# A change to a kernel

A Trainium2 kernel in Tile for eight cores. Each change is traced through the code before it is run; then its result is given, and at the end why.

## The inputs

From the reference program:

~~~python
D_MODEL = 1024
BATCH = 1
SEQ = 1024
DEPTH = 2
DIFF_HEADS = 4
DIFF_QK_DIM = 32
DIFF_V_DIM = 2 * DIFF_QK_DIM
ATTN_BLOCK = 128
DIL_HEADS = 6
DIL_HEAD_DIM = 64
DIL_PATTERNS = ((128, 1), (512, 4), (2048, 16))
DIL_BLOCK = 128
SSD_HEADS = 6
SSD_HEAD_DIM = 64
SSD_GROUPS = 2
SSD_HEADS_PER_GROUP = SSD_HEADS // SSD_GROUPS
SSD_STATE = 128
SSD_CONV = 4
SSD_CHUNK = 128
SSD_INNER = SSD_HEADS * SSD_HEAD_DIM
SSD_XBC = SSD_INNER + 2 * SSD_GROUPS * SSD_STATE
DIFF_WIDTH = DIFF_HEADS * DIFF_V_DIM
DIL_WIDTH = DIL_HEADS * DIL_HEAD_DIM
MIX_WIDTH = DIFF_WIDTH + DIL_WIDTH + SSD_INNER
IN_SIZES = (DIFF_HEADS * 2 * DIFF_QK_DIM, DIFF_HEADS * 2 * DIFF_QK_DIM, DIFF_WIDTH,
            DIL_WIDTH, DIL_WIDTH, DIL_WIDTH,
            SSD_INNER, SSD_XBC, SSD_HEADS)
IN_WIDTH = sum(IN_SIZES)
IN_OFFSETS = tuple(sum(IN_SIZES[:i + 1]) for i in range(len(IN_SIZES) - 1))
D_FF = 2816
FFN_CONV = 3
ROPE_THETA = 10000.0
NORM_EPS = 1e-6
~~~

The reference program's inputs, by name, type and shape, before any split over the cores:

~~~text
x: bfloat16 [1, 1024, 1024]
pre_mix_norm: bfloat16 [2, 1024]
w_in: bfloat16 [2, 1024, 3206]
diff_lambda: bfloat16 [2, 4, 32]
diff_head_norm: bfloat16 [2, 64]
ssd_conv_w: bfloat16 [2, 4, 896]
ssd_conv_b: bfloat16 [2, 896]
ssd_dt_bias: bfloat16 [2, 6]
ssd_A_log: bfloat16 [2, 6]
ssd_D: bfloat16 [2, 6]
ssd_norm: bfloat16 [2, 384]
w_out: bfloat16 [2, 1024, 1024]
post_mix_norm: bfloat16 [2, 1024]
pre_ffn_norm: bfloat16 [2, 1024]
ffn_up: bfloat16 [2, 1024, 5632]
ffn_conv_w: bfloat16 [2, 3, 5632]
ffn_conv_b: bfloat16 [2, 5632]
ffn_down: bfloat16 [2, 2816, 1024]
post_ffn_norm: bfloat16 [2, 1024]
~~~

## The kernel

This version passes the check below. Parts that the changes do not touch are left out, as marked.

~~~python
import math
from contextlib import ExitStack
import numpy as np
import ml_dtypes
import concourse.bass as bass
from concourse import mybir
from concourse.libnrt import PhysicalAddress, get_dma_mask_from_physical, logical_to_physical_core_id
BF = mybir.dt.bfloat16
HF = mybir.dt.float16
F32 = mybir.dt.float32
A = mybir.AluOpType
F = mybir.ActivationFunctionType
# ... lines 13 to 16 left out
S = 1024
# ... lines 18 to 26 left out
def _tables():
    r = np.arange(128)
    pos = np.arange(S, dtype=np.float64)
    tabs = np.zeros((2, 128, 2, S))
# ... lines 31 to 50 left out
    j = np.arange(S)
    maskq = np.zeros((2, 128, S))
# ... lines 53 to 69 left out
def kernel(tc, ins, outs):
# ... lines 71 to 76 left out
    def dbg(name, ap):
        if DBG is not None:
            DBG(tc, name, ap)
    def after(inst, *prev, info=SYNC):
        for p_ in prev:
            tc.add_manual_dep(inst.ins, p_.ins.name, info, reason="order")
    class Tables:
        cur = None
        load = None
        used = []
    def table(name):
        i = nc.scalar.preload_act_table_set(name)
        after(i, *Tables.used, info=NOSYNC)
        if Tables.load is not None:
            after(i, Tables.load, info=NOSYNC)
        Tables.load, Tables.used = i, []
    def act(out, in_, func, **kw):
        i = nc.scalar.activation(out, in_, func, **kw)
        if func in (F.Exp, F.Ln, F.Silu):
            after(i, Tables.load, info=NOSYNC)
            Tables.used.append(i)
        return i
    EXPSET, SILUSET = "natural_log_exp_and_others", "silu_and_others"
    with ExitStack() as es:
        cp = es.enter_context(tc.tile_pool(name="cp", bufs=1))
        wp = es.enter_context(tc.tile_pool(name="wp", bufs=1))
        hpool = es.enter_context(tc.tile_pool(name="hp", bufs=1))
        sp = es.enter_context(tc.tile_pool(name="sp", bufs=2))
        psum = {}
        nphase = [0]
        def phase(nb):
# ... lines 108 to 112 left out
            psum["b"] = st.enter_context(tc.tile_pool(name=f"pb{i_}", bufs=nb, space=PSUM, reuse_waits="tile"))
            psum["s"] = st.enter_context(tc.tile_pool(name=f"ps{i_}", bufs=8 - 2 * nb, space=PSUM, reuse_waits="tile"))
        phase(2)
        def warm(n, width=128):
            pw = small([128, width])
            for _ in range(n):
                nc.tensor.matmul(pw[:], lhsT=ident, rhs=ident[:, 0:width], start=True, stop=True)
        def big(shape=(128, 1024), dt=F32):
            return psum["b"].tile(list(shape), dt, tag="big", name="big")
        def small(shape, dt=F32):
            return psum["s"].tile(list(shape), dt, tag="sm", name="sm")
        def lnexp(ss, n, cols, tag):
            ln = sp.tile([128, cols], F32, name=f"ln_{tag}")
            act(ln[:], ss, F.Ln, bias=eps[:], scale=1.0 / n)
            rs = sp.tile([128, cols], F32, name=f"rs_{tag}")
            act(rs[:], ln[:], F.Exp, scale=-0.5)
            return rs
        xin = cp.tile([128, D], BF, name="xin")
        nc.sync.dma_start(out=xin[:], in_=ins["x"][0])
        grow = cp.tile([128, 128], BF, name="grow")
        nc.vector.memset(grow[:], 0.0)
        table(EXPSET)
        eye = cp.tile([128, 128], HF, name="eye")
        nc.scalar.dma_start(out=eye[:], in_=T["eye"][:])
        ident = eye[:]
        sq = cp.tile([128, 2, 128], BF, name="sq")
        nc.scalar.dma_start(out=sq[:], in_=T["sq"][:])
        causT, identb = (sq[:, i, :] for i in range(2))
        crow = cp.tile([128, 128], BF, name="crow")
        nc.vector.memset(crow[:], 0.0)
# ... lines 143 to 148 stand in the diff
        nc.vector.memset(one[:], 1.0)
        gpt = small([128, 32], BF)
        nc.tensor.transpose(gpt[:], grow[0:32, :], identb[0:32, 0:32])
        gT = cp.tile([128, 32], F32, name="gT")
        nc.vector.tensor_copy(gT[:], gpt[:])
        W = [dict(), dict()]
        def load_qkv(l, which, *gate):
            if "qkv" not in W[l]:
                W[l]["qkv"] = wp.tile([128, 8, 3, 2, 64], BF, name="wqkv")
            w = W[l]["qkv"]
            src = ins["w_in"][l]
# ... lines 160 to 166 left out
        def load_ssd(l, *gate):
            w = wp.tile([128, 8, 1286], BF, name="wssd")
            for c0, c1 in ((384, 1286), (0, 384)):
                after(nc.sync.dma_start(out=w[:, :, c0:c1], in_=ins["w_in"][l][:, 1920 + c0:1920 + c1].rearrange("(k p) c -> p k c", p=128)), *gate)
            W[l]["ssd"] = w
        def load_out(l, *gate):
            w = wp.tile([128, 8, 1024], BF, name="wout")
            for h in range(2):
                after(nc.sync.dma_start(out=w[:, 4 * h:4 * h + 4, :], in_=ins["w_out"][l, 512 * h:512 * h + 512].rearrange("(k p) c -> p k c", p=128)), *gate)
            W[l]["out"] = w
        def load_up(l, *gate):
            w = wp.tile([128, 8, 2, FC], BF, name="wup")
            for gv in range(2):
                o = nc.sync.snap(pid * FC + gv * DFF)
                after(nc.sync.dma_start(out=w[:, :, gv, :], in_=ins["ffn_up"][l][:, bass.ds(o, FC)].rearrange("(k p) c -> p k c", p=128)), *gate)
            W[l]["up"] = w
        def load_down(l, fp, *gate):
            w = fp.tile([128, 8, 3, 1024], BF, name="wdown")
            for j in range(3):
                n = FT[j]
                after(nc.sync.dma_start(out=w[:n, :, j, :], in_=ins["ffn_down"][l].rearrange("(r c) d -> c r d", r=8)[j * 128:j * 128 + n]), *gate)
            W[l]["down"] = w
        load_qkv(0, (0, 1))
        x = cp.tile([128, D], F32, name="x")
        xb = cp.tile([128, D], BF, name="xin")
        def sumsq(src_halves, tag):
            ss = sp.tile([128, 2], F32, name=f"ss_{tag}")
            for h, s_ in enumerate(src_halves):
                jk = sp.tile([128, 512], BF, name="junk")
                nc.scalar.activation(jk[:], s_, F.Square, accum_out=ss[:, h:h + 1])
# ... lines 197 to 200 left out
        def make_h(ss, goff, xsrc):
            rs = lnexp(ss[:], D, 1, "h")
            xn = sp.tile([128, D], HF, name="xnorm", bufs=1)
            hts = []
            tiles = [hpool.tile([128, 8, 2, 128], HF, name=f"HT{i}") for i in range(4)]
            with tc.collective(replica_groups=GROUPS, shared_outs=[t[:] for t in tiles], sems=4) as cc:
                incs = []
                for h in range(2):
                    c = slice(512 * h, 512 * h + 512)
                    nc.vector.tensor_scalar(xn[:, c], xsrc[:, c], rs[:], None, op0=A.mult)
                    pt = small([128, 4, 128], HF)
                    for k in range(4):
                        nc.tensor.transpose(pt[:, k, :], xn[:, (4 * h + k) * 128:(4 * h + k + 1) * 128], ident)
                    ht = hpool.tile([128, 4, 128], HF, name=f"hT{h}")
                    last_h[0] = nc.vector.tensor_mul(ht[:], pt[:], gT[:, goff + 4 * h:goff + 4 * h + 4].unsqueeze(2).broadcast_to([128, 4, 128]))
                    hts.append(ht)
                    for i in (2 * h, 2 * h + 1):
                        incs.append(cc.remote_dma_broadcast_einops(
                            tiles[i][:].rearrange("p r k t -> p r (k t)"),
                            ht[:, 2 * (i % 2):2 * (i % 2) + 2, :].rearrange("p k t -> p (k t)"),
                            remote_sem=cc.sems[i], repeat="R p f -> S p R f"))
# ... lines 222 to 225 left out
        def allgather(pool, src, n, name, dt=BF):
            t = pool.tile([128, 8, n], dt, name=name)
            with tc.collective(replica_groups=GROUPS, shared_outs=[t[:]], sems=1) as cc:
                inc = cc.remote_dma_broadcast_einops(t[:], src, remote_sem=cc.sems[0], repeat="R p f -> S p R f")
# ... lines 230 to 232 left out
        def post_norm(pm, gain, last=False):
# ... lines 234 to 236 left out
            for h in range(2):
                jk = sp.tile([128, 512], BF, name="junk")
                nc.scalar.activation(jk[:], pm[h][:], F.Square, accum_out=ss[:, h:h + 1])
# ... lines 240 to 244 left out
            for h in range(2):
# ... lines 246 to 248 left out
                if not last:
                    jk = sp.tile([128, 512], BF, name="junk")
                    nc.scalar.activation(jk[:], x[:, c], F.Square, accum_out=ss[:, h:h + 1])
# ... lines 252 to 259 left out
        h0 = last_h[0]
        gate0 = [h0]
        def load(dst, src, *gate):
            after(nc.sync.dma_start(out=dst, in_=src), *(gate or gate0))
        qsc = cp.tile([128, 1], F32, name="qsc")
        load(qsc[:], T["qsc"][bass.ds(typ, 1)].rearrange("o p b -> (o p) b"))
        perm = cp.tile([128, 128], HF, name="perm")
        load(perm[:], T["perm"][bass.ds(typ, 1)].rearrange("o p b -> (o p) b"))
        load_qkv(0, (2,), h0)
        tabs = cp.tile([128, 2, S], HF, name="tabs")
        load(tabs[:], T["tabs"][bass.ds(typ, 1)].rearrange("o p a b -> (o p) a b"))
# ... lines 271 to 287 stand in the diff
            load(t[:], ap.partition_broadcast(128))
            return t
        P = [dict(), dict()]
        def load_params(l):
            p = P[l]
            p["dtb"] = bcast(f"dtb{l}", ins["ssd_dt_bias"][l], 6)
            p["al"] = bcast(f"alog{l}", ins["ssd_A_log"][l], 6)
            p["D"] = bcast(f"ssdD{l}", ins["ssd_D"][l], 6)
            p["ssdn"] = bcast(f"ssdn{l}", ins["ssd_norm"][l], 384)
            p["dh"] = bcast(f"dhn{l}", ins["diff_head_norm"][l], 64)
            p["lm"] = bcast(f"lam{l}", ins["diff_lambda"][l].rearrange("a b -> (a b)"), 128)
        def load_norms(l):
            p = P[l]
            p["pmn"] = bcast(f"pmn{l}", ins["post_mix_norm"][l], D)
            p["pfn"] = bcast(f"pfn{l}", ins["post_ffn_norm"][l], D)
            fr = p["fr"] = cp.tile([4, 2, FC], BF, name=f"frow{l}")
            for gv in range(2):
                o = nc.sync.snap(pid * FC + gv * DFF)
                load(fr[0:3, gv, :], ins["ffn_conv_w"][l][:, bass.ds(o, FC)])
                load(fr[3:4, gv, :], ins["ffn_conv_b"][l:l + 1, bass.ds(o, FC)])
        def derive_mix(l):
            p = P[l]
            li = 0.8 - 0.6 * math.exp(-0.3 * l)
            lp = cp.tile([128, 2, 32], F32, name=f"lp{l}")
            lv = p["lm"][:].rearrange("p (a b c) -> p a b c", a=2, b=2)
            nc.vector.tensor_mul(lp[:], lv[:, :, 0, :], lv[:, :, 1, :])
            ls = cp.tile([128, 2], F32, name=f"ls{l}")
            nc.vector.reduce_sum(ls[:], lp[:], axis=X)
            p["dhn"] = cp.tile([128, 64], F32, name=f"dhg{l}")
            nc.vector.tensor_scalar_mul(p["dhn"][:], p["dh"][:], 1.0 - li)
            ea = cp.tile([128, 6], F32, name=f"ea{l}")
            le = cp.tile([128, 2], F32, name=f"le{l}")
            p["A"] = cp.tile([128, 6], F32, name=f"A{l}")
            p["nlam"] = cp.tile([128, 1], F32, name=f"nlam{l}")
            def exps():
                act(ea[:], p["al"][:], F.Exp)
                act(le[:], ls[:], F.Exp)
# ... lines 325 to 330 left out
        def derive_ffn(l):
            p = P[l]
            fr = p["fr"]
            pt = small([128, 6, 4], BF)
            t = cp.tile([128, 6, 4], F32, name=f"fT{l}")
            for gv in range(2):
                for j in range(3):
                    n = FT[j]
                    nc.tensor.transpose(pt[:n, 3 * gv + j, :], fr[:, gv, 128 * j:128 * j + n], identb[0:4, 0:4])
# ... lines 340 to 343 left out
        diags = [None, None]
        def make_diags(l, *gate):
            dg = cp.tile([128, 4, 7, 128], HF, name="cdiag")
            for m in range(7):
                w4 = cT[:, 28 * l + m:28 * l + 28:7]
                i_ = nc.gpsimd.tensor_mul(dg[:, :, m, :], ident.unsqueeze(1).broadcast_to([128, 4, 128]), w4.unsqueeze(2).broadcast_to([128, 4, 128]))
                after(i_, *gate)
            diags[l] = dg
        make_diags(0)
        load_params(0)
        for l in range(2):
# ... lines 355 to 357 left out
            else:
                hts, HT, trig_h = make_h(ss, 8, x)
                warm(5)
# ... lines 361 to 363 left out
            mp = mxs.enter_context(tc.tile_pool(name=f"mx{l}", bufs=1, reuse_waits="tile"))
            order = tc.manual_schedule(engines={mybir.EngineType.PE, mybir.EngineType.Activation, mybir.EngineType.DVE})
            order.__enter__()
            wq, wssd = w["qkv"], w["ssd"]
            raw = [mp.tile([128, S], HF, name=f"PT{i}", bufs=2)[:] for i in range(2)]
            qk = [mp.tile([128, S], HF, name=f"qk{i}") for i in range(2)]
            QT, KT = qk
            pqk = []
            mneg = mp.tile([128, 8, 2], F32, name="mneg")
            den = mp.tile([128, 8, 2], F32, name="den")
            osrc = mp.tile([128, 8, 128], HF, name="osrc")
            V = mp.tile([128, 8, 128], HF, name="V")
# ... lines 376 to 383 stand in the diff
                cs = slice(512 * c, 512 * c + 512)
                nc.scalar.activation(raw[0][:, cs], pq[:, 0, :], F.Copy, scale=qsc[:])
                nc.scalar.activation(raw[1][:, cs], pq[:, 1, :], F.Copy)
            def rope(c):
                cs = slice(512 * c, 512 * c + 512)
                for i in range(2):
                    pw = small([128, 512])
                    nc.tensor.matmul(pw[:], lhsT=perm[:], rhs=raw[i][:, cs], start=True, stop=True)
                    t1 = mp.tile([128, 512], HF, name="ropet1", bufs=2)
                    nc.vector.tensor_mul(t1[:], raw[i][:, cs], tabs[:, 0, cs])
                    t2 = mp.tile([128, 512], HF, name="ropet2", bufs=2)
                    nc.vector.tensor_mul(t2[:], pw[:], tabs[:, 1, cs])
                    nc.vector.tensor_add(qk[i][:, cs], t1[:], t2[:])
            def proj_v(t0, t1, pv=None, c0=None):
                if pv is None:
                    pv, c0 = small([128, 4, 128]), t0
                for t in range(t0, t1):
                    for k in range(8):
                        nc.tensor.matmul(pv[:, t - c0, :], lhsT=HT[k // 2][:, t, k % 2, :], rhs=wq[:, k, 2].rearrange("p a b -> p (a b)"), start=(k == 0), stop=(k == 7))
                return pv, c0
            def evac_v(pv, c0):
                nc.scalar.activation(V[:, c0:c0 + 4, :], pv[:], F.Copy)
# ... lines 406 to 423 stand in the diff
                sc, pss = Sc[qb]
                nc.vector.tensor_tensor_reduce(out=sc[:, a, :n], in0=pss[a][:, :n], in1=maskq[:, (7 - qb) * 128:], scale=-1.0, scalar=-NEG, op0=A.add, op1=A.min, accum_out=mneg[:, qb, a:a + 1])
            def score(qb):
                score_mm(qb)
                score_max(qb, 0)
                score_max(qb, 1)
# ... lines 430 to 436 stand in the diff
            def trans(qb):
                pq = Pq.pop(qb)
                nb = qb + 1
# ... lines 440 to 446 stand in the diff
                        PTs[qb].append(PT[:, a])
                    nc.scalar.activation(PT[:], pt[:], F.Copy)
                    return
                for a in range(2):
                    pt = small([128, nb, 128], HF)
                    PT = mp.tile([128, nb, 128], HF, name=f"PT{a}", bufs=2)
                    for kb in range(nb):
                        nc.tensor.transpose(pt[:, kb, :], pq[:, a, kb * 128:kb * 128 + 128], ident)
                    if a == 0:
                        nc.scalar.activation(PT[:], pt[:], F.Copy)
                    else:
                        nc.vector.tensor_copy(PT[:], pt[:])
                    PTs[qb].append(PT[:])
            def av(qb):
                PT = PTs.pop(qb)
                rd = sp.tile([128, 2, 1], F32, name="rden")
                nc.vector.reciprocal(rd[:], den[:, qb, :].unsqueeze(2))
                po = small([128, 2, 64])
                for a in range(2):
                    for kb in range(qb + 1):
                        nc.tensor.matmul(po[:, a, :], lhsT=PT[a][:, kb, :], rhs=V[:, kb, 64 * a:64 * a + 64], start=(kb == 0), stop=(kb == qb))
                nc.vector.tensor_mul(osrc[:, qb, :].rearrange("p (a d) -> p a d", a=2), po[:], rd[:].broadcast_to([128, 2, 64]))
            def mt(shape, dt_, name):
                return mp.tile(list(shape), dt_, name=name)
            xs = mt([128, 7, 132], HF, "xs")
            siz = mt([128, 384], HF, "siz")
            dtx = mt([128, 6], F32, "dtx")
            cvs = mt([128, 7, 128], HF, "cvs")
            xn = mt([128, 5, 128], HF, "xn")
            xh = xn[:, 0:3, :].rearrange("p a (b c) -> p (a b) c", b=2)
            dt, a_, nab, edt, ldt, tot_ = (mt([128, 6], F32, n_) for n_ in ("dt", "a_", "nab", "edt", "ldt", "tot"))
            ag = mt([128, 6, 128], HF, "ag")
            eac = mt([128, 12], F32, "eac")
# ... lines 480 to 486 stand in the diff
                for m0, m1 in ((0, 4), (4, 7)):
                    px = small([128, 4, 128])
                    for m in range(m0, m1):
                        for k in range(8):
                            nc.tensor.matmul(px[:, m - m0, :], lhsT=wssd[:, k, 384 + m * 128:384 + (m + 1) * 128], rhs=hts[k // 4][:, k % 4, :], start=(k == 0), stop=(k == 7))
                    nc.vector.tensor_copy(hs[:, m0:m1, :], px[:, 0:m1 - m0, 125:128])
                    nc.scalar.activation(xs[:, m0:m1, 3:131], px[:, 0:m1 - m0, :], F.Copy)
                    if m0 == 0 and mid is not None:
                        mid()
                R["halo"], R["trig"] = allgather(mp, hs[:].rearrange("p a b -> p (a b)"), 21, "halo", HF)
            def ssd_pz():
                pz = R["pz"] = small([128, 390])
                for k in range(8):
                    nc.tensor.matmul(pz[:, 0:384], lhsT=hts[k // 4][:, k % 4, :], rhs=wssd[:, k, 0:384], start=(k == 0), stop=(k == 7))
                for k in range(8):
                    nc.tensor.matmul(pz[:, 384:390], lhsT=hts[k // 4][:, k % 4, :], rhs=wssd[:, k, 1280:1286], start=(k == 0), stop=(k == 7))
                nc.vector.tensor_add(dtx[:], pz[:, 384:390], p["dtb"][:])
                nc.vector.scalar_tensor_tensor(nab[:], dtx[:], -1.0, dtx[:], op0=A.mult, op1=A.min)
            def ssd_siz():
                act(siz[:], R["pz"][:, 0:384], F.Silu)
            def ssd_halo():
                hpd = mt([128, 21, 8], F32, "hpd")
                nc.vector.tensor_mul(hpd[:], R["halo"][:].rearrange("p r f -> p f r"), sel[:, 72:80].unsqueeze(1).broadcast_to([128, 21, 8]))
                with nc.allow_low_precision("one nonzero term"):
                    nc.vector.reduce_sum(xs[:, :, 0:3], hpd[:].rearrange("p (a b) r -> p a b r", a=7), axis=X)
# ... lines 512 to 535 stand in the diff
                R["mix"][1]()
                nc.vector.scalar_tensor_tensor(dt[:], dtx[:], 0.0, ldt[:], op0=A.max, op1=A.add)
                nc.vector.tensor_mul(a_[:], dt[:], p["A"][:])
                nc.gpsimd.tensor_mul(ag[:], fsq[:, 1:2, :].broadcast_to([128, 6, 128]), a_[:].unsqueeze(2).broadcast_to([128, 6, 128]))
            def ssd_ptn():
                ptn = small([128, 5, 128], HF)
                for m in range(5):
                    nc.tensor.transpose(ptn[:, m, :], cvs[:, m, :], ident)
                nc.vector.tensor_copy(xn[:], ptn[:])
            def ssd_pc():
                pc = small([128, 18])
                for i in range(3):
                    nc.tensor.matmul(pc[:, 6 * i:6 * i + 6], lhsT=fsq[:, i, :], rhs=a_[:], start=True, stop=True)
                act(eac[:], pc[:, 0:12], F.Exp)
                R["pc"] = pc
            def ssd_xd():
                pc = R["pc"]
                nc.vector.tensor_copy(tot_[:], pc[:, 12:18])
                nc.vector.tensor_copy(st8[:, 384:390], tot_[:])
                nc.vector.tensor_sub(st8[:, 390:396], tot_[:], st8[:, 384:390])
                nc.vector.tensor_mul(xdt[:], xh, dt[:].unsqueeze(2).broadcast_to([128, 6, 64]))
                xdd = R["xdd"] = mt([128, 6, 64], BF, "xdd")
                nc.vector.tensor_mul(xdd[:], xdt[:], eac[:, 6:12].unsqueeze(2).broadcast_to([128, 6, 64]))
            def ssd_state():
                xdd = R["xdd"]
                pst = small([128, 2, 192])
                for g in range(2):
                    nc.tensor.matmul(pst[:, g, :], lhsT=xn[:, 3 + g, :], rhs=xdd[:, 3 * g:3 * g + 3, :].rearrange("p a b -> p (a b)"), start=True, stop=True)
                nc.scalar.activation(st8[:, 0:384], pst[:].rearrange("p a b -> p (a b)"), F.Copy)
                R["sta"], R["trig"] = allgather(mp, st8[:], 396, "sta")
            def ssd_cb():
# ... lines 567 to 573 stand in the diff
                for h in range(6):
                    nc.tensor.matmul(pl[:, h, :], lhsT=ag[:, h, :], rhs=causT, start=True, stop=True)
# ... lines 576 to 581 stand in the diff
                nc.vector.tensor_add(yd[:], yd[:], pyd[:])
                ydf = yd[:].rearrange("p a b -> p (a b)")
                nc.gpsimd.tensor_mul(ydf, ydf, siz[:])
            def ssd_weights():
                sta = R["sta"]
                tt = mt([128, 8, 6], F32, "tt")
                nc.vector.tensor_add(tt[:], sta[:, :, 384:390], sta[:, :, 390:396])
                wt = mt([128, 8, 6, 8], F32, "y")
                nc.vector.tensor_mul(wt[:], tt[:].rearrange("p j h -> p h j").unsqueeze(1).broadcast_to([128, 8, 6, 8]), sel[:, 0:64].rearrange("p (c j) -> p c j", c=8).unsqueeze(2).broadcast_to([128, 8, 6, 8]))
                ws = mt([128, 8, 6], F32, "ws")
                nc.vector.reduce_sum(ws[:], wt[:], axis=X)
                nc.vector.tensor_add(ws[:], ws[:], sel[:, 64:72].unsqueeze(2).broadcast_to([128, 8, 6]))
                we = R["we"] = mt([128, 8, 6], F32, "we")
                act(we[:], ws[:], F.Exp)
            def ssd_we():
                sta, we = R["sta"], R["we"]
                pr = R["pr"] = sta[:, :, 0:384].rearrange("p c (a b) -> p c a b", a=6)
                for c in range(4):
                    nc.gpsimd.tensor_mul(pr[:, c], pr[:, c], we[:, c, :].unsqueeze(2).broadcast_to([128, 6, 64]))
            def ssd_prev():
                pr, we = R["pr"], R["we"]
# ... lines 603 to 611 stand in the diff
                for n_, c in enumerate((0, 1, 2, 4, 5, 3, 6, 7)):
                    nc.tensor.matmul(ppv[:], lhsT=identb, rhs=pr[:, c].rearrange("p a b -> p (a b)"), start=(n_ == 0), stop=(n_ == 7))
                prev = R["prev"] = mt([128, 384], BF, "prev")
                nc.scalar.activation(prev[:], ppv[:], F.Copy)
            def ssd_out2():
                prev = R["prev"]
                pyo = R["pyo"] = small([128, 6, 64])
                for g in range(2):
                    nc.tensor.matmul(pyo[:, 3 * g:3 * g + 3, :].rearrange("p a b -> p (a b)"), lhsT=cvs[:, 5 + g, :], rhs=prev[:, 192 * g:192 * g + 192], start=True, stop=True)
            def ssd_y():
                pyo = R["pyo"]
                y = mt([128, 6, 64], F32, "y")
                nc.vector.tensor_mul(y[:], pyo[:], esz[:])
                nc.vector.tensor_add(y[:], y[:], yd[:])
                yf = R["yf"] = y[:].rearrange("p a b -> p (a b)")
                ssg = mt([128, 2], F32, "ssg")
                for g in range(2):
                    jk = sp.tile([128, 512], BF, name="junk")
                    nc.scalar.activation(jk[:, :192], yf[:, 192 * g:192 * g + 192], F.Square, accum_out=ssg[:, g:g + 1])
                R["rsg"] = lnexp(ssg[:], 192, 2, "g")
            osd = mt([128, 384], HF, "osd")
# ... lines 633 to 638 left out
            od = mp.tile([128, 4, 64], F32, name="od")
            oq = mp.tile([128, 4, 64], F32, name="oq")
            sso = mp.tile([128, 4], F32, name="sso")
            odb = mp.tile([128, 4, 64], HF, name="odb")
            odf = odb[:].rearrange("p a b -> p (a b)")
            kidx = [5, 6, 7, 2, 3, 4, 0, 1]
            mT = [mp.tile([128, n_, 128], HF, name=f"mT{i_}") for i_, n_ in enumerate((3, 3, 2))]
            og = mp.tile([128, 8, 128], HF, name="og")
# ... lines 647 to 649 left out
            def tr(a0, a1, g):
                pt = small([128, 4, 128], HF)
                for i in range(a0, a1):
                    nc.tensor.transpose(pt[:, i - a0, :], srcs[i], ident)
                nc.vector.tensor_copy(mT[g][:], pt[:, 0:a1 - a0, :])
            def om(i, c):
                nc.tensor.matmul(pmx[c][:], lhsT=mT[i // 3][:, i % 3, :], rhs=w["out"][:, kidx[i], 512 * c:512 * c + 512], start=(i == omo[0]), stop=(i == omo[-1]), skip_group_check=True)
            def weights():
                gate0[0] = R["trig"]
                if l == 0:
                    load_norms(0)
                load_out(l, R["trig"])
                load_up(l, R["trig"])
                if l == 0:
                    load_params(1)
                    load_norms(1)
                    load_qkv(1, (0, 1, 2), R["trig"])
            def exchange():
                dbg(f"osrc{l}", osrc[:].rearrange("p a b -> p (a b)"))
                with tc.collective(replica_groups=GROUPS, shared_outs=[og[:]], sems=1) as cc:
                    inc = cc.remote_dma_broadcast_einops(og[:], osrc[:], remote_sem=cc.sems[0], rearrange="R P S F -> S P R F")
                    cc.wait_inc(cc.sems[0], inc, acquire=[og[:]])
                pmx.extend([small([128, 512]) for _ in range(2)])
            def combine1():
                nc.vector.scalar_tensor_tensor(od[:], og[:, 0:4, 64:128], p["nlam"][:], og[:, 0:4, 0:64], op0=A.mult, op1=A.add)
                nc.vector.tensor_mul(oq[:], od[:], od[:])
                nc.vector.reduce_sum(sso[:], oq[:], axis=X)
                R["rso"] = lnexp(sso[:], 64, 4, "o")
            def combine2():
                for h in range(4):
                    nc.vector.scalar_tensor_tensor(odb[:, h, :], od[:, h, :], R["rso"][:, h:h + 1], p["dhn"][:], op0=A.mult, op1=A.mult)
                dbg(f"od{l}", odb[:].rearrange("p a b -> p (a b)"))
# ... lines 682 to 800 stand in the diff
            warm(10)
            tr(3, 6, 1)
            for i in range(3, 6):
                om(i, 0)
                om(i, 1)
# ... lines 806 to 817 stand in the diff
            warm(70)
            mxs.close()
            ss = post_norm(pmx, p["pmn"])
            order.__exit__(None, None, None)
            dbg(f"x{l}", x[:])
            phase(3)
            hts, HT, trig_f = make_h(ss, 16 + 8 * l, x)
            derive_ffn(l)
            warm(24)
            table(SILUSET)
# ... lines 828 to 830 left out
            fp = ffs.enter_context(tc.tile_pool(name=f"ff{l}", bufs=1, reuse_waits="tile"))
            load_down(l, fp, trig_f)
            wup, wd, fT = w["up"], w["down"], p["fT"]
            aTs = [fp.tile([128, 8, 128], BF, name=f"aT{j}") for j in range(3)]
            pu = {}
            order = [(0, 0), (1, 0), (0, 1), (1, 1), (0, 2), (1, 2)]
            with tc.collective(replica_groups=GROUPS, shared_outs=[t[:] for t in aTs], sems=3) as cc:
                def conv(gv, j):
# ... lines 839 to 841 left out
                    acc = fp.tile([128, S], F32, name="acc", bufs=3)
                    nc.scalar.activation(acc[:n, :], u[:n, :], F.Identity, scale=f_[:, 2:3], bias=f_[:, 3:4])
                    nc.vector.scalar_tensor_tensor(acc[:n, 1:], u[:n, :S - 1], f_[:, 1:2], acc[:n, 1:], op0=A.mult, op1=A.add)
                    nc.vector.scalar_tensor_tensor(acc[:n, 2:], u[:n, :S - 2], f_[:, 0:1], acc[:n, 2:], op0=A.mult, op1=A.add)
# ... lines 846 to 850 left out
                for gj in order[:2]:
                    pu[gj] = big()
# ... lines 853 to 857 left out
                for i, (gv, j) in enumerate(order):
                    if i >= 2:
                        pu[(gv, j)] = big()
# ... lines 861 to 864 left out
                    if gv == 0:
                        sg = fp.tile([128, S], BF, name="sg", bufs=2)
                        act(sg[:n, :], acc[:n, :], F.Silu)
                        sgs[j] = sg
                    else:
                        at = fp.tile([128, 8, 128], BF, name=f"at{j}")
                        nc.vector.tensor_mul(at[:n].rearrange("p a b -> p (a b)"), sgs[j][:n, :], acc[:n, :])
                        incs.append(cc.remote_dma_broadcast_einops(aTs[j][:n], at[:n], remote_sem=cc.sems[j], rearrange="R P S F -> S P R F"))
# ... lines 873 to 876 left out
            pd = [small([128, 512]) for _ in range(2)]
# ... lines 878 to 881 left out
            if l == 0:
                warm(70)
# ... lines 884 to 889 left out
        outg = [hpool.tile([128, 8, 256], BF, name=f"HT{i}") for i in range(4)]
        for t in outg:
            nc.gpsimd.memset(t[:], 0.0)
        same = all(logical_to_physical_core_id(c, 0, trn_type="TRN2") == logical_to_physical_core_id(c, 1, trn_type="TRN2") for c in range(128))
# ... lines 894 to 910 left out
~~~

## The check

Each version is built for the chip and then run in the instruction-level simulator with its race detector on. The run must end, and the outputs must be finite and agree with the reference within bounds. A version can fail by a data race, a semaphore race, a deadlock, NaN or inf, wrong values, a read of memory that it has not written, or a refusal by the build. The simulator fills memory that was never written with NaN and refuses most reads of bytes that still belong to an earlier tile. Tile gives a tile its slot at its first write; tiles of one tag take their slots in the order in which the code first writes them, while other ready work may be reordered; a deadlock over slots is found when the kernel is built. The race detector takes semaphore waits and drains, with what follows from them, as order. Queue order serves between TensorE's matmuls and transposes, except in the row-tile case below; on another engine it does not order a compute instruction's write after an earlier compute instruction's read, whatever the distance. It also counts as data races, when nothing orders them, two engines on one PSUM bank and 32-partition quadrant, reads included; two matmuls from different row tiles of one tiling mode into one bank and quadrant; and two Pool instructions in which different Q7 cores both read or both write the same 16 partitions, the cores being counted from each operand's start partition. A wait on an engine's compute instruction covers its earlier compute instructions. Most reads of SBUF or PSUM bytes last written under another tensor's name are refused, padding included.

## Change 1, to the kernel above

~~~diff
--- before.py
+++ after.py
@@ -143,6 +143,7 @@
         nc.sync.dma_start(out=grow[0:16, :], in_=ins["pre_mix_norm"][:, :].rearrange("l (a b) -> (l a) b", b=128))
         nc.sync.dma_start(out=grow[16:32, :], in_=ins["pre_ffn_norm"][:, :].rearrange("l (a b) -> (l a) b", b=128))
         nc.sync.dma_start(out=crow[0:56, :], in_=ins["ssd_conv_w"].rearrange("l c (a b) -> (l c a) b", b=128))
+        nc.sync.dma_start(out=crow[56:70, :], in_=ins["ssd_conv_b"][:, :].rearrange("l (a b) -> (l a) b", b=128))
         eps = cp.tile([128, 1], F32, name="eps")
         nc.vector.memset(eps[:], EPS)
         one = cp.tile([128, 1], F32, name="one")
@@ -271,17 +272,13 @@
         maskq = cp.tile([128, S], F32, name="maskq")
         load(maskq[:], T["maskq"][bass.ds(typ, 1)].rearrange("o p b -> (o p) b"))
         load_ssd(0, h0)
-        brow = cp.tile([1, 2, 896], BF, name="brow")
-        load(brow[:], ins["ssd_conv_b"][:, :].unsqueeze(0))
         sel = cp.tile([128, 80], F32, name="sel")
         load(sel[:], T["sel"][bass.ds(pid, 1)].rearrange("o b -> (o b)").partition_broadcast(128))
         fsq = cp.tile([128, 3, 128], F32, name="fsq")
         load(fsq[:], T["fsq"][:])
-        ones65 = cp.tile([128, 128], HF, name="ones65")
-        nc.vector.memset(ones65[:], 1.0)
-        cpt = small([128, 56], BF)
-        nc.tensor.transpose(cpt[:], crow[0:56, :], identb[0:56, 0:56])
-        cT = cp.tile([128, 56], F32, name="cT")
+        cpt = small([128, 70], BF)
+        nc.tensor.transpose(cpt[:], crow[0:70, :], identb[0:70, 0:70])
+        cT = cp.tile([128, 70], F32, name="cT")
         nc.vector.tensor_copy(cT[:], cpt[:])
         def bcast(name, ap, n, dt=BF):
             t = cp.tile([128, n], dt, name=name)
@@ -376,8 +373,8 @@
             def proj_qk(c, mid=None):
                 pq = big((128, 2, 512))
                 for k in range(8):
-                    if k == 4 and mid is not None:
-                        mid()
+                    if mid is not None and k in mid:
+                        mid[k]()
                     for i in range(2):
                         nc.tensor.matmul(pq[:, i, :], lhsT=wq[:, k, i].rearrange("p a b -> p (a b)"), rhs=HT[k // 2][:, 4 * c:4 * c + 4, k % 2, :], start=(k == 0), stop=(k == 7), skip_group_check=True)
                 pqk.append(pq)
@@ -406,18 +403,15 @@
             Pq, PTs, Sc = {}, {}, {}
             def score_mm(qb):
                 n = (qb + 1) * 128
-                if n <= 256:
+                if n <= 512:
                     pss = [small((128, n))[:] for _ in range(2)]
-                elif n <= 512:
-                    b = big((128, 2, 512))
-                    pss = [b[:, 0, :], b[:, 1, :]]
                 else:
                     pss = [big()[:, :], big()[:, :]]
                 for k0 in range(0, n, 512):
                     kn = min(512, n - k0)
                     for a in range(2):
                         nc.tensor.matmul(pss[a][:, k0:k0 + kn], lhsT=QT[64 * a:64 * a + 64, qb * 128:qb * 128 + 128], rhs=KT[64 * a:64 * a + 64, k0:k0 + kn], start=True, stop=True)
-                sc = mp.tile([128, 2, S if qb > 1 else 128 * (qb + 1)], F32, name="sc" if qb > 1 else f"sc{qb}", bufs=2 if qb > 1 else 1)
+                sc = mp.tile([128, 2, S if qb > 3 else (384, 512)[qb % 2]], F32, name="sc" if qb > 3 else ("scE", "scO")[qb % 2], bufs=2 if qb > 3 else 1)
                 Sc[qb] = (sc, pss)
             def score_max(qb, a):
                 n = (qb + 1) * 128
@@ -430,7 +424,7 @@
             def expo(qb, a=None):
                 n = (qb + 1) * 128
                 if a in (0, None):
-                    Pq[qb] = mp.tile([128, 2, S], HF, name="pq", bufs=3)
+                    Pq[qb] = mp.tile([128, 2, S if qb > 1 else n], HF, name="pq" if qb > 1 else f"pq{qb}", bufs=3 if qb > 1 else 1)
                 sc, pq = Sc[qb][0], Pq[qb]
                 for a_ in ((0, 1) if a is None else (a,)):
                     act(pq[:, a_, :n], sc[:, a_, :n], F.Exp, scale=-1.0, bias=mneg[:, qb, a_:a_ + 1], accum_out=den[:, qb, a_:a_ + 1])
@@ -440,7 +434,7 @@
                 PTs[qb] = []
                 if qb < 4:
                     pt = small([128, 2, nb, 128], HF)
-                    PT = mp.tile([128, 2, nb, 128], HF, name="PT1", bufs=2)
+                    PT = mp.tile([128, 2, nb, 128], HF, name=("PTs", "PTs", "PT0", "PT1")[qb], bufs=1 if qb < 2 else 2)
                     for a in range(2):
                         for kb in range(nb):
                             nc.tensor.transpose(pt[:, a, kb, :], pq[:, a, kb * 128:kb * 128 + 128], ident)
@@ -480,7 +474,6 @@
             st8 = mt([128, 396], BF, "st8")
             xdt = mt([128, 6, 64], HF, "xdt")
             yd = mt([128, 6, 64], F32, "yd")
-            G = mt([128, 6, 128], BF, "G")
             R = {}
             def ssd_proj(mid=None):
                 hs = mt([128, 7, 3], HF, "hs")
@@ -512,24 +505,24 @@
             def ssd_conv(mid=None):
                 R["mix"] = derive_mix(l)
                 pcv = [small([128, 4, 128]) for _ in range(2)]
-                for m in range(7):
-                    if m == 2 and mid is not None:
-                        mid()
-                    nc.tensor.matmul(pcv[m // 4][:, m % 4, :], lhsT=brow[:, l, 128 * m:128 * m + 128], rhs=ones65[0:1, :], start=True, stop=False)
-                    for j in range(4):
-                        nc.tensor.matmul(pcv[m // 4][:, m % 4, :], lhsT=diags[l][:, j, m, :], rhs=xs[:, m, j:j + 128], start=False, stop=(j == 3))
                 if l == 0:
                     table(SILUSET)
                     ssd_siz()
-                act(cvs[:, 0:4, :], pcv[0][:], F.Silu)
-                act(cvs[:, 4:7, :], pcv[1][:, 0:3, :], F.Silu)
+                for m in range(7):
+                    if m == 4 and mid is not None:
+                        mid()
+                    pc_ = pcv[m // 4][:, m % 4, :]
+                    for j in range(4):
+                        nc.tensor.matmul(pc_, lhsT=diags[l][:, j, m, :], rhs=xs[:, m, j:j + 128], start=(j == 0), stop=(j == 3))
+                for m in range(7):
+                    act(cvs[:, m, :], pcv[m // 4][:, m % 4, :], F.Silu, bias=cT[:, 56 + 7 * l + m:57 + 7 * l + m])
                 table(EXPSET)
                 act(edt[:], nab[:], F.Exp)
                 act(ldt[:], edt[:], F.Ln, bias=one[:])
                 R["mix"][0]()
             def ssd_D():
                 nc.gpsimd.tensor_mul(yd[:], xh, p["D"][:].unsqueeze(2).broadcast_to([128, 6, 64]))
-            esz = mt([128, 6, 64], F32, "esz")
+            esz = mt([128, 6, 64], HF, "esz")
             def ssd_esz():
                 nc.gpsimd.tensor_mul(esz[:], siz[:].rearrange("p (a b) -> p a b", a=6), eac[:, 0:6].unsqueeze(2).broadcast_to([128, 6, 64]))
             def ssd_dt():
@@ -567,7 +560,7 @@
                 pcb = small([128, 2, 128])
                 for g in range(2):
                     nc.tensor.matmul(pcb[:, g, :], lhsT=cvs[:, 3 + g, :], rhs=cvs[:, 5 + g, :], start=True, stop=True)
-                cbm = R["cbm"] = mt([128, 2, 128], BF, "cbm")
+                cbm = R["cbm"] = mt([128, 2, 128], BF, "hpd")
                 nc.vector.tensor_mul(cbm[:], pcb[:], causT.unsqueeze(1).broadcast_to([128, 2, 128]))
             def ssd_decay():
                 pl = big((128, 8, 128))
@@ -576,6 +569,7 @@
                 E = R["E"] = mt([128, 6, 128], BF, "E")
                 act(E[:], pl[:, 0:6, :], F.Exp)
             def ssd_yd():
+                G = R["E"]
                 pyd = small([128, 6, 64])
                 for h in range(6):
                     nc.tensor.matmul(pyd[:, h, :], lhsT=G[:, h, :], rhs=xdt[:, h, :], start=True, stop=True)
@@ -603,9 +597,9 @@
                 for c in (4, 5, 6, 7):
                     nc.vector.tensor_mul(pr[:, c], pr[:, c], we[:, c, :].unsqueeze(2).broadcast_to([128, 6, 64]))
             def ssd_G():
-                E, cbm = R["E"], R["cbm"]
+                G, cbm = R["E"], R["cbm"]
                 for g in range(2):
-                    nc.gpsimd.tensor_mul(G[:, 3 * g:3 * g + 3, :], E[:, 3 * g:3 * g + 3, :], cbm[:, g:g + 1, :].broadcast_to([128, 3, 128]))
+                    nc.gpsimd.tensor_mul(G[:, 3 * g:3 * g + 3, :], G[:, 3 * g:3 * g + 3, :], cbm[:, g:g + 1, :].broadcast_to([128, 3, 128]))
             def ssd_out1():
                 pr = R["pr"]
                 ppv = small([128, 384])
@@ -682,119 +676,127 @@
             omo = (3, 4, 5, 6, 7, 0, 1, 2)
             if l == 0:
                 proj_qk(0)
-                proj_qk(1, lambda: rope(0))
-                evac_v(*proj_v(0, 4))
+                proj_qk(1, {4: lambda: rope(0)})
+                v0 = proj_v(0, 2)
+                score(3)
+                evac_v(*proj_v(2, 4, *v0))
+                expo(3)
                 rope(1)
                 v1 = proj_v(4, 8)
+                score(2)
+                evac_v(*v1)
+                trans(3)
                 score(7)
-                evac_v(*v1)
+                expo(2)
+                ssd_proj(lambda: score_mm(1))
+                weights()
+                trans(2)
                 expo(7)
-                def first():
-                    score_mm(6)
-                    score_max(6, 0)
-                ssd_proj(first)
-                weights()
-                score_max(6, 1)
+                score(6)
+                score_max(1, 0)
+                score_max(1, 1)
+                score(0)
+                av(3)
                 trans(7)
+                av(2)
                 ssd_pz()
                 expo(6)
-                score(5)
+                expo(1)
+                expo(0)
+                score_mm(5)
                 ssd_halo()
                 ssd_conv()
+                score_max(5, 0)
+                score_max(5, 1)
                 av(7)
                 ssd_dt()
                 ssd_ptn()
-                score_mm(4)
+                expo(5, 0)
                 ssd_pc()
                 ssd_xd()
                 ssd_D()
+                expo(5, 1)
                 ssd_state()
                 ssd_esz()
                 load_ssd(1, R["trig"])
-                expo(5)
-                score_max(4, 0)
-                score_max(4, 1)
+                score(4)
                 trans(6)
+                trans(1)
                 R["mix"][2]()
-                trans(5)
                 av(6)
                 expo(4)
+                trans(5)
+                av(1)
+                trans(0)
                 ssd_cb()
                 ssd_decay()
-                score(3)
-                av(5)
-                trans(4)
-                expo(3)
+                av(0)
                 ssd_weights()
                 ssd_we()
+                trans(4)
+                av(5)
                 ssd_G()
-                score(2)
-                trans(3)
-                score(1)
-                score(0)
-                expo(2)
-                av(4)
             else:
                 ssd_proj()
                 ssd_pz()
                 ssd_siz()
                 proj_qk(0)
                 ssd_halo()
-                proj_qk(1, lambda: rope(0))
-                ssd_conv(lambda: rope(1))
-                score(7)
-                evac_v(*proj_v(0, 4))
-                ssd_dt()
-                ssd_ptn()
-                expo(7, 0)
-                score_mm(6)
-                score_max(6, 0)
-                ssd_pc()
-                ssd_xd()
-                expo(7, 1)
-                score_max(6, 1)
-                evac_v(*proj_v(4, 8))
-                ssd_D()
+                ssd_conv(lambda: rope(0))
+                def early():
+                    ssd_pc()
+                    ssd_xd()
+                    ssd_D()
+                    score(3)
+                def early0():
+                    ssd_ptn()
+                    ssd_dt()
+                proj_qk(1, {2: early0, 5: early})
                 ssd_state()
                 ssd_esz()
                 weights()
+                expo(3)
+                score(2)
+                rope(1)
+                evac_v(*proj_v(0, 4))
+                expo(2)
+                trans(3)
+                score(7)
+                evac_v(*proj_v(4, 8))
+                score(1)
+                av(3)
+                trans(2)
+                expo(7)
+                score(6)
                 R["mix"][2]()
                 trans(7)
+                av(2)
+                score(0)
                 expo(6)
-                score(5)
                 ssd_cb()
                 ssd_decay()
+                score(5)
                 trans(6)
                 av(7)
+                expo(1)
+                expo(0)
+                expo(5)
                 ssd_weights()
                 ssd_we()
-                expo(5)
                 score(4)
+                trans(1)
+                av(1)
+                trans(0)
+                av(0)
                 ssd_G()
                 trans(5)
+                av(6)
                 expo(4)
-                score(3)
-                av(6)
                 trans(4)
-                expo(3)
-                score(2)
                 av(5)
-                trans(3)
-                score(1)
-                score(0)
-                expo(2)
-                av(4)
-            expo(1)
-            expo(0)
             ssd_prev()
-            trans(2)
             ssd_yd()
-            av(3)
-            trans(1)
-            trans(0)
-            av(2)
-            av(1)
-            av(0)
+            av(4)
             exchange()
             ssd_out1()
             ssd_out2()
@@ -806,12 +808,16 @@
             combine1()
             ssd_y()
             combine2()
+            warm(20)
+            tr(6, 8, 2)
             ssd_out3()
-            tr(6, 8, 2)
+            warm(10)
             for i in range(6, 8):
                 om(i, 0)
                 om(i, 1)
+            warm(10)
             tr(0, 3, 0)
+            warm(6)
             for c in range(2):
                 for i in range(3):
                     om(i, c)
~~~

### Trace

1. The hunks, in order.
- Setup DMA: `ssd_conv_b` goes into `crow[56:70]`.
- Setup: `brow` and `ones65` go; `cpt` and `cT` widen from 56 to 70 columns.
- `proj_qk`: `mid` becomes a dict keyed by k.
- `score_mm`: n of 384 and 512 move from "big" to two "sm" tiles; new SBUF tags scE (384 wide) and scO (512 wide), one buffer each.
- `expo`: tags pq0 and pq1. `trans`: PTs for qb 0 and 1, PT0 for 2, PT1 for 3.
- `G` goes and aliases `E`; `cbm` takes tag hpd; `esz` becomes fp16.
- `ssd_conv`: the bias moves from a K=1 matmul to the ACT bias; seven Silu instructions.
- Both layer schedules and the tail are reordered; three `warm` calls are added.

2. Bias layout. `(l a) b` of [2, 896] gives 14 rows of 128, filling `crow[56:70]` exactly. `nc.vector.memset(crow[:], 0.0)` comes earlier on the same tile, so Tile orders the DMA after it. The transpose of `crow[0:70, :]` against `identb[0:70, 0:70]` gives [128, 70] bf16: an even count at unit step, which the Trainium skill's PSUM page requires of 2-byte transposes if each element is to keep its address. Column `56 + 7 * l + m` is 56 for l=0, m=0, 62 for l=0, m=6, and 69 for l=1, m=6. Weight columns `28 * l + m` keep their places. The bias operand is a [128, 1] fp32 SBUF slice, legal for ACT.

3. Do the conv groups still start cleanly? Each m now has `start=(j == 0)` and `stop=(j == 3)`, and finishes before the next m starts, so clearing the bank's bits spoils no open group. Do the Silus race the matmuls in that bank? All seven `act` calls follow all matmuls in the code, so Tile's same-bank dependency makes ACT m=0 wait for PE m=3 in `pcv[0]`, and m=4 wait for m=6 in `pcv[1]`.

4. Activation tables. In layer 0, `expo(6)`, `expo(1)` and `expo(0)` precede `table(SILUSET)`. Then come siz, the seven Silus and `table(EXPSET)`; `expo(5, 0)` follows. In layer 1 the first Exp after the Silus comes after `table(EXPSET)`. Each is in `Tables.used`, so no load passes them.

5. "sm" slots, layer 0 (four). rope(0) takes 1 and 2, v0 takes 3, score(3) takes 4 and 1 (freed by the rope multiply). `evac_v` frees 3, `score_max(3)` frees 4 and 1. rope(1), v1, score(2) and trans(3) follow, each read shortly after. In `ssd_proj`, px is evacuated before `mid()`; score_mm(1) holds two slots until `score_max(1, …)`. Meanwhile the second px and trans(2) need one each: at most four. DVE reaches score_max(1) after score(6), which needs only "big", so there is no cycle. Later pz holds one slot over `ssd_conv`, with pcv two; `ssd_siz()` is issued before the conv matmuls and frees pz.

6. "sm" slots, layer 1. First writes run pcv[0], the two rope pw, pcv[1], because `mid()` precedes m=4: four slots. rope(0) needs raw from `proj_qk(0)`, evacuated earlier on ACT. Inside `proj_qk(1)`, ptn, pc and two score(3) tiles make four; ptn is read by DVE at once. `ssd_ptn` before `ssd_dt` needs only cvs, and `ssd_pc` at k=5 follows `ssd_dt`, which writes `a_`. score(3) uses QT and KT columns below 512, written by rope(0). The open pq groups lie in "big" banks of their own.

7. "big" slots. Layer 1: score(6) takes both; pl takes one after its max; score(5) needs pl's slot, freed by `act(E[:], …)`. That ACT instruction follows expo(6), which needs earlier DVE work and, for its `pq` slot, trans(3). No cycle.

8. SBUF tags. pq (three buffers), both layers: 3, 2, 7, 6, 5, 4; 6 reuses 3's slot after trans(3), 5 reuses 2's after trans(2), 4 reuses 7's after trans(7). sc (two): 7, 6, 5, 4; the first write of 5 follows expo(7), of 4 follows expo(6). scO: score 3 then 1, expo(3) between them; scE: 2 then 0, expo(2) between. PTs: trans(1), av(1), trans(0). PT0: raw, 2, 7, 6, 5, 4; PT1: raw, 3, 7, 6, 5, 4. For 7 the raw slot is free after rope(1); for 6, av(2) and av(3) are done; for 5, av(7); for 4, av(6). Sizes fit: [2, 4, 128] equals 1024.

9. Completeness. av runs 3, 2, 7, 6, 1, 0, 5, 4 in layer 0 and 3, 2, 7, 1, 0, 6, 5, 4 in layer 1, so `osrc` is full before `exchange()`. av(3) needs only `V[:, 0:4]`, evacuated before it; av(7) follows the second `evac_v`.

10. Aliases. hpd is 672 bytes and was last read by the halo `reduce_sum`; cbm is 512 bytes, wholly written by DVE in `ssd_cb` after Tile's release of hpd. `ssd_G` multiplies E in place on Pool: same start partition, so each core touches its own rows, and the two g columns are disjoint. `ssd_yd` then reads `R["E"]`. fp16 esz holds Silu times a decay factor, well in range; DVE multiplies it with one PSUM input, pyo.

11. Row tiles. score's a=0 and a=1 write separate one-bank tiles. Slots they inherit within the layer had a DVE or ACT reader, which the release waits on. Whether layer 0 issues a `warm` before its first score stands in left-out lines; a full-height matmul would be another tiling mode.

12. Space. cp loses 3584 + 256 and gains 64 after padding. mp gains 4096 + 1536 + 1024 and loses 1536 + 512 + 768, that is +3840. Net growth is about 64 bytes; left-out tiles prevent a total.

13. Tail. pyo takes one slot; `warm(10)` and `tr(3, 6, 1)` take theirs before pmx takes two, at `om(3, 0)` and `om(3, 1)`. After `ssd_y` pyo is free, so `warm(20)` and `tr(6, 8, 2)` fit. By `kidx`, sources 6 and 7 are weight blocks 0 and 1, the differential part that `combine2` writes, so ordering `ssd_out3` later is consistent; the `srcs` line itself is left out. om still starts at i=3 and stops at i=2.

14. Weighing. No fault was found. The riskiest new access is score(3) in "sm" slots inside `proj_qk(1)`, closed by the immediate DVE reads of ptn, pc and the scores. Residual doubts are the near-zero space margin change and left-out users of removed names. The forecast is that it passes.

Verdict before the run: it passes the check (chance of passing: 83 in 100).

### Result

The version passed the check.

## Why change 1 passed

A near version deadlocked:

~~~text
concourse.bass_interp.DeadlockException: Deadlock detected!
Tile pq_757 (needed by I-758, InstActivation from kernel.py::94) is waiting for a slot of tag 'pq' (without tag= or offset=, a tile's tag is its name) of pool 'mx0' (bufs=3); all of that tag's slots are held by pq_651, pq_654, pq_657.
If the tiles on a line above must be live at the same time, raise bufs= for their tag or give some of them another tag.
Core 0, ins I-763, InstActivation from kernel.py::94 deadlocked waiting for instruction I-758, InstActivation from kernel.py::94 to start in instruction I-763
[cut]
~~~

From that version to this one:

~~~diff
--- before.py
+++ after.py
@@ -425,5 +425,5 @@
                 n = (qb + 1) * 128
                 if a in (0, None):
-                    Pq[qb] = mp.tile([128, 2, S], HF, name="pq", bufs=3)
+                    Pq[qb] = mp.tile([128, 2, S if qb > 1 else n], HF, name="pq" if qb > 1 else f"pq{qb}", bufs=3 if qb > 1 else 1)
                 sc, pq = Sc[qb][0], Pq[qb]
                 for a_ in ((0, 1) if a is None else (a,)):
@@ -561,5 +561,5 @@
                 for g in range(2):
                     nc.tensor.matmul(pcb[:, g, :], lhsT=cvs[:, 3 + g, :], rhs=cvs[:, 5 + g, :], start=True, stop=True)
-                cbm = R["cbm"] = mt([128, 2, 128], BF, "cbm")
+                cbm = R["cbm"] = mt([128, 2, 128], BF, "hpd")
                 nc.vector.tensor_mul(cbm[:], pcb[:], causT.unsqueeze(1).broadcast_to([128, 2, 128]))
             def ssd_decay():
~~~

The place where it could most easily have broken is the layer 0 `expo` sequence. The order is `expo(6)`, `expo(1)`, `expo(0)`, then `expo(5, 0)`, while `trans(6)`, `trans(1)` and `trans(0)`, which release those tiles, come later.

In the near version all of these use tag `pq` with `bufs=3`. The message names three holders, `pq_651`, `pq_654`, `pq_657`, likely those of 6, 1 and 0: each `expo` makes one tile and two activations, which fits the spacing of 3. `pq_757`, likely that of 5, finds no slot. ACT keeps its written order, so `act(eac[:], ...)` (likely I-763) stands behind it. PE in turn waits in `ssd_state` for `xdd`, which needs `eac`, and `trans(6)` lies behind that. The rule, from the code and the message: a fourth tile of a three-slot tag must wait for a release, and here the release lies behind that wait.

`name="pq" if qb > 1 else f"pq{qb}"` gives 1 and 0 their own slots. At `expo(5, 0)` only 6 is then live under `pq`; at `expo(4)`, `trans(6)` has been written, so 5 and 4 are live. Layer 1 writes `trans(6)` before `expo(1)`.

The trace in hindsight. The forecast was right. Step 8 decided it: it counts `pq` as 3, 2, 7, 6, 5, 4 over three buffers, with each reuse after its `trans`. That recounts correctly. It leaves unsaid that the separate `pq0` and `pq1` are what clear layer 0, and step 14 names score(3)'s PSUM slots as riskiest instead.

Step 1 is false: "three `warm` calls are added". The tail adds four: `warm(20)`, `warm(10)`, `warm(10)` and `warm(6)`. Step 11's "separate one-bank tiles" holds only for qb up to 3: from qb 4 on, each `big()` tile of 1024 fp32 columns spans two banks, though the two tiles are still separate.

Steps 6 and 7 take four "sm" and two "big" slots for layer 1, which rests on left-out lines, since `phase(3)` runs in between. Steps 11, 12 and 13 also rest partly on left-out lines, as they say. The pass settles the row-tile, space and removed-name doubts for the checker only; the chip was not run.

To carry over. When a change reorders producers and releases under manual per-engine order, list for each pool tag the tiles live at each first write, and check that no release of a needed slot is queued behind the instruction that waits for it.
